# A change to a kernel

A Trainium2 kernel in Tile. Each change is traced through the code before it is run; then its result is given, and at the end why.

## The inputs

From the reference program:

~~~python
D_MODEL = 1024
BATCH = 1
SEQ = 1024
DEPTH = 1
D_FF = 2816
FFN_RES = 0.5
GLA_HEADS = 4
GLA_DK = 128
GLA_DV = 256
GLA_RANK = 16
GLA_TAU = 16.0
DN_HEADS = 8
DN_DK = 128
DN_DV = 128
CONV_K = 4
CHUNK = 64
EPS = 1e-6
GLA_QK = GLA_HEADS * GLA_DK
GLA_V = GLA_HEADS * GLA_DV
DN_QK = DN_HEADS * DN_DK
DN_V = DN_HEADS * DN_DV
IN_SIZES = (GLA_QK, GLA_QK, GLA_V, GLA_V, GLA_RANK,
            DN_QK, DN_QK, DN_V, DN_V, DN_HEADS, DN_HEADS,
            D_MODEL, D_MODEL)
D_IN = sum(IN_SIZES)
kernel_name = "macaron_gla_gdn_gated_merge"
_drawn_inputs = setup_inputs
def setup_inputs(seed: int = 0) -> dict:
    key = jax.random.key(seed)
    ks = jax.random.split(key, 24)
    L = DEPTH
    f32 = jnp.float32
    def dense(k, fan_in, shape):
        return jax.random.normal(k, shape, f32) * fan_in ** -0.5
    def gain(k, shape):
        return 1.0 + 0.02 * jax.random.normal(k, shape, f32)
    dt = jnp.exp(jax.random.uniform(ks[11], (L, DN_HEADS), f32, math.log(1e-3), math.log(1e-1)))
    return {
        "x": jax.random.normal(ks[0], (BATCH, SEQ, D_MODEL), f32),
        "ffn1_norm": gain(ks[1], (L, D_MODEL)),
        "ffn1_w_gate": dense(ks[2], D_MODEL, (L, D_MODEL, D_FF)),
        "ffn1_w_up": dense(ks[3], D_MODEL, (L, D_MODEL, D_FF)),
        "ffn1_w_down": dense(ks[4], D_FF, (L, D_FF, D_MODEL)),
        "mix_norm": gain(ks[5], (L, D_MODEL)),
        "w_in": dense(ks[6], D_MODEL, (L, D_MODEL, D_IN)),
        "w_gla_gate": dense(ks[7], GLA_RANK, (L, GLA_RANK, GLA_QK)),
        "b_gla_gate": 0.1 * jax.random.normal(ks[8], (L, GLA_QK), f32),
        "conv_w": dense(ks[9], CONV_K, (L, CONV_K, 2 * DN_QK + DN_V)),
        "dn_a_log": jnp.log(jax.random.uniform(ks[10], (L, DN_HEADS), f32, 1.0, 16.0)),
        "dn_dt_bias": dt + jnp.log(-jnp.expm1(-dt)),
        "gla_head_norm": gain(ks[12], (L, GLA_DV)),
        "dn_head_norm": gain(ks[13], (L, DN_DV)),
        "w_out": dense(ks[14], D_MODEL, (L, D_MODEL, D_MODEL)),
        "ffn2_norm": gain(ks[15], (L, D_MODEL)),
        "ffn2_w_gate": dense(ks[16], D_MODEL, (L, D_MODEL, D_FF)),
        "ffn2_w_up": dense(ks[17], D_MODEL, (L, D_MODEL, D_FF)),
        "ffn2_w_down": dense(ks[18], D_FF, (L, D_FF, D_MODEL)),
        "final_norm": gain(ks[19], (D_MODEL,)),
    }
def setup_inputs(seed=0):
    import zlib
    import numpy as np
    out = dict(_drawn_inputs(seed))
    spreads = {}
    factors = {'ffn1_norm': 5.222,
     'mix_norm': 3.413,
     'b_gla_gate': 4.49,
     'gla_head_norm': 31.164,
     'dn_head_norm': 28.932,
     'ffn2_norm': 21.067,
     'final_norm': 8.042}
    for name, (base, spread) in spreads.items():
        noise = np.random.default_rng([zlib.crc32(name.encode()), seed]).standard_normal(out[name].shape)
        drawn = base * np.exp(spread * noise) if base else spread * noise
        out[name] = __import__('jax').numpy.asarray(drawn.astype(out[name].dtype))
    for name, factor in factors.items():
        out[name] = (out[name] * factor).astype(out[name].dtype)
    return out
~~~

## The kernel

This version passes the check below. Parts that the changes do not touch are left out, as marked.

~~~python
from contextlib import ExitStack
import concourse.bass as bass
import concourse.tile as tile
from concourse import mybir
from concourse._compat import with_exitstack
F32 = mybir.dt.float32
F32R = mybir.dt.float32r
I32 = mybir.dt.int32
AF = mybir.ActivationFunctionType
ALU = mybir.AluOpType
PSUM = bass.MemoryType.PSUM
DRAM = bass.MemoryType.DRAM
P = 128
T = 1024
D = 1024
FF = 2816
KT = D // P
NF = FF // P
EPS = 1e-6
NEG = -1e30
NCH = T // P
QSQ = (EPS * P * P) ** 0.5
BLOCKS = [[0, 1], [2, 3, 4, 5], [6, 7, 8, 9], [10, 11, 12, 13], [14, 15, 16, 17], [18, 19, 20, 21]]
HALVES = ((0, 512), (512, 512))
FIRST = ((0, 256), (256, 256), (512, 512))
LAST = ((0, 512), (512, 256), (768, 256))
OBLOCKS = [[0, 1, 2, 3], [4, 5, 6, 7]]
C_ID, C_ONE, C_TRI, C_MIN, C_N = 0, 128, 256, 384, 512
P_F1, P_MX, P_F2, P_FN, P_GN, P_DN, P_BG, P_CW, P_AL, P_DT, P_N = (
    0, 8, 16, 24, 32, 34, 35, 39, 135, 136, 137)
SMALL = 0
U_DK, U_DQ, U_DV, U_GK, U_GQ, U_GV, U_GR, U_MA, U_DG, U_MB = (
    1, 9, 17, 25, 29, 33, 41, 49, 57, 65)
N_UNITS = 73
@with_exitstack
def tile_macaron_hybrid(
    ctx: ExitStack,
    tc: tile.TileContext,
    xT: bass.AP,
    cst: bass.AP,
    eye: bass.AP,
    par: bass.AP,
    wlr: bass.AP,
    g1: bass.AP,
    u1: bass.AP,
    d1: bass.AP,
    win: bass.AP,
    wout: bass.AP,
    g2: bass.AP,
    u2: bass.AP,
    d2: bass.AP,
    out: bass.AP,
):
    nc = tc.nc
    const = ctx.enter_context(tc.tile_pool(name="const", bufs=1))
    dram = ctx.enter_context(tc.tile_pool(name="dram", bufs=1, space=DRAM))
    xn = ctx.enter_context(tc.tile_pool(name="xn", bufs=1))
    wp = ctx.enter_context(tc.tile_pool(name="wp", bufs=4))
    nc.scalar.preload_act_table_set("sqrt_and_others")
    cs = const.tile([P, C_N], F32, name="cs")
    pr = const.tile([P, P_N], F32, name="pr")
    nc.scalar.dma_start(out=cs, in_=cst)
    nc.scalar.dma_start(out=pr, in_=par)
    epsb = const.tile([P, 1], F32, name="epsb")
    nc.vector.memset(epsb, EPS)
    def sqrt_table():
        tc.keep_in_program_order(nc.scalar.preload_act_table_set("sqrt_and_others"))
    ident = cs[:, C_ID:C_ID + P]
    ones = cs[:, C_ONE:C_ONE + P]
    tri = cs[:, C_TRI:C_TRI + P]
    minmask = cs[:, C_MIN:C_MIN + P]
    def load_unit(src):
        res = []
        for hf in range(2):
            raw = wp.tile([P, 512], F32, name="raw", tag="raw", bufs=2)
            nc.sync.dma_start(out=raw, in_=src[:, hf * 512:hf * 512 + 512])
            wh = wp.tile([P, 512], F32R, name="wh", tag="wh")
            wl = wp.tile([P, 512], F32R, name="wl", tag="wl")
            with tc.high_priority(offset=400):
                nc.scalar.copy(out=wh, in_=raw)
                nc.vector.tensor_sub(out=wl, in0=raw, in1=wh.bitcast(F32))
            res += [(wh[:, k * P:(k + 1) * P], wl[:, k * P:(k + 1) * P]) for k in range(4)]
        return res
    def split(src, hi, lo, eng=None):
        nc.scalar.copy(out=hi, in_=src)
        (eng or nc.vector).tensor_sub(out=lo, in0=src, in1=hi.bitcast(F32))
    def dense(ps, wcols, xs, m=P, segs=None):
        n = len(wcols)
        groups = [[g] for g in segs] if segs else [HALVES]
        for group in groups:
            for i in range(n):
                (wh, wl), (xh, xl) = wcols[i], xs[i]
                for a, (w, x) in enumerate(((wh, xl), (wl, xh), (wh, xh))):
                    for s0, sn in group:
                        sl = slice(s0, s0 + sn)
                        nc.tensor.matmul(out=ps[:m, sl], lhsT=w[:, :m], rhs=x[:, sl],
                                         start=(i == 0 and a == 0), stop=(i == n - 1 and a == 2))
    def dense_pair(items, xs, segs):
        for g in segs:
            for ps, w, m in items:
                dense(ps, w, xs, m, (g,))
    def rsqrt_newton(pool, v, n, tag, bufs=None):
        y = pool.tile([P, n], F32, name=tag, tag=tag, bufs=bufs)
        t = pool.tile([P, n], F32, name=tag + "q", tag=tag + "q", bufs=bufs)
        nc.scalar.activation(out=t, in_=v, func=AF.Ln)
        nc.scalar.activation(out=y, in_=t, func=AF.Exp, scale=-0.5)
        nc.scalar.activation(out=t, in_=y, func=AF.Square)
        nc.vector.scalar_tensor_tensor(out=t, in0=v, scalar=-0.5, in1=t, op0=ALU.mult, op1=ALU.mult)
        nc.vector.scalar_tensor_tensor(out=y, in0=t, scalar=1.5, in1=y, op0=ALU.add, op1=ALU.mult)
        return y
    def rms_rstd(h, seg, tp, pp):
        s0, sn = seg
        sl, nb = slice(s0, s0 + sn), sn // P
        accs = []
        for k in range(KT):
            sq = tp.tile([P, 512], F32, name="sq", tag="nacc" if k < 2 else "nsq", bufs=2)
            nc.scalar.activation(out=sq[:, :sn], in_=h[k][:, sl], func=AF.Square)
            if k < 2:
                accs.append(sq)
            else:
                eng = nc.gpsimd if k % 2 == 0 else nc.vector
                eng.tensor_add(out=accs[k % 2][:, :sn], in0=accs[k % 2][:, :sn], in1=sq[:, :sn])
        ps = pp.tile([P, T], F32, name="ps", tag="ps")
        for c in range(nb):
            for i in range(2):
                nc.tensor.matmul(out=ps[:, c * P:(c + 1) * P], lhsT=accs[i][:, c * P:(c + 1) * P], rhs=ones,
                                 start=(i == 0), stop=(i == 1))
        v, y, t = (tp.tile([P, 4], F32, name=n, tag=n, bufs=2)[:, :nb] for n in ("nv", "ny", "nt"))
        nc.scalar.activation(out=t, in_=ps[:, 0:sn:P], func=AF.Sqrt, scale=1.0 / D, bias=epsb)
        nc.vector.tensor_scalar(out=v, in0=ps[:, 0:sn:P], scalar1=1.0 / D, scalar2=EPS, op0=ALU.mult, op1=ALU.add)
        nc.vector.reciprocal(out=y, in_=t)
        nc.vector.tensor_mul(out=t, in0=y, in1=y)
        nc.vector.scalar_tensor_tensor(out=t, in0=t, scalar=-0.5, in1=v, op0=ALU.mult, op1=ALU.mult)
        nc.vector.scalar_tensor_tensor(out=y, in0=t, scalar=1.5, in1=y, op0=ALU.add, op1=ALU.mult)
        for c in range(nb):
            nc.tensor.matmul(out=ps[:, 512 + c * P:512 + (c + 1) * P], lhsT=y[:, c:c + 1].broadcast_to([P, P]),
                             rhs=ident, start=True, stop=True)
        return ps[:, 512:512 + sn]
    def norm_split(h, seg, wcol, res, tp, pp):
        s0, sn = seg
        sl = slice(s0, s0 + sn)
        y = rms_rstd(h, seg, tp, pp)
        for k in range(KT):
            if s0 == 0:
                res.append(new_x(k))
            n = tp.tile([P, 512], F32, name="n", tag="nx", bufs=3)[:, :sn]
            nc.vector.scalar_tensor_tensor(out=n, in0=h[k][:, sl], scalar=pr[:, wcol + k:wcol + k + 1], in1=y,
                                           op0=ALU.mult, op1=ALU.mult)
            split(n, res[k][0][:, sl], res[k][1][:, sl], nc.gpsimd if k % 2 else nc.vector)
    def new_x(k):
        return (xn.tile([P, T], F32R, name=f"xh{k}", tag=f"xh{k}"),
                xn.tile([P, T], F32R, name=f"xl{k}", tag=f"xl{k}"))
    def block_units(blocks):
        base, units = 0, []
        for b in blocks:
            nd = 8 // len(b)
            units.append([(base + i, i * nd, nd) for i in range(KT // nd)])
            base += KT // nd
        return units
    def accumulate(wd, units, acts, h, scale, ptile, seg=None):
        nb = len(acts)
        for ui, d0, nd in units:
            w = load_unit(wd[ui])
            for dd in range(nd):
                cols = [w[j * nd + dd] for j in range(nb)]
                hd = h[d0 + dd]
                ps = ptile()
                dense(ps, cols, acts, segs=seg and (seg,))
                sl = slice(seg[0], seg[0] + seg[1]) if seg else slice(0, T)
                with tc.high_priority(offset=600 if seg else 0):
                    nc.vector.scalar_tensor_tensor(out=hd[:, sl], in0=ps[:, sl], scalar=scale, in1=hd[:, sl],
                                                   op0=ALU.mult, op1=ALU.add)
    def ffn(h, xs, wg, wu, wd, tp, pp, first, last, after):
        units = block_units(BLOCKS)
        def ptile():
            return pp.tile([P, T], F32, name="ps", tag="ps")
        def gate_up(j):
            gps, ups = ptile(), ptile()
            if j == 0:
                dense_pair(((gps, load_unit(wg[j]), P), (ups, load_unit(wu[j]), P)), xs, first)
            else:
                dense(gps, load_unit(wg[j]), xs)
                dense(ups, load_unit(wu[j]), xs)
            s = tp.tile([P, T], F32, name="s", tag="s", bufs=2)
            nc.scalar.activation(out=s, in_=gps, func=AF.Silu)
            nc.vector.tensor_mul(out=s, in0=s, in1=ups)
            ah = tp.tile([P, T], F32R, name="ah", tag="ah", bufs=5)
            al = tp.tile([P, T], F32R, name="al", tag="al", bufs=5)
            split(s, ah, al)
            return ah, al
        prev = None
        for bi, b in enumerate(BLOCKS):
            acts = []
            for j in b:
                acts.append(gate_up(j))
                if prev is not None:
                    accumulate(wd, *prev, h, 0.5, ptile)
                    prev = None
            prev = (units[bi], acts)
        sqrt_table()
        for seg in last:
            accumulate(wd, *prev, h, 0.5, ptile, seg)
            after(seg)
    h_d = dram.tile([P, KT, T], F32, name="h_d")
    y_d = dram.tile([KT, P, T], F32, name="y_d")
    def pool(st, name, bufs=1, **kw):
        return st.enter_context(tc.tile_pool(name=name, bufs=bufs, reuse_waits="tile", **kw))
    def pools(st, i):
        return pool(st, f"t{i}"), pool(st, f"p{i}", 4, space=PSUM)
    with ExitStack() as st:
        hp = pool(st, "h1")
        tp, pp = pools(st, 1)
        ha = hp.tile([P, KT, T], F32, name="ha")
        h = [ha[:, k] for k in range(KT)]
        for s0, sn in FIRST:
            nc.sync.dma_start(out=ha[:, :, s0:s0 + sn], in_=xT[:, :, s0:s0 + sn].rearrange("k p t -> p k t"))
        xs, xs2 = [], []
        def between(seg):
            sl = slice(seg[0], seg[0] + seg[1])
            norm_split(h, seg, P_MX, xs2, tp, pp)
        for seg in FIRST:
            norm_split(h, seg, P_F1, xs, tp, pp)
        ffn(h, xs, g1, u1, d1, tp, pp, FIRST, HALVES, between)
        with tc.high_priority(offset=-4000):
            for k in range(KT):
                nc.gpsimd.dma_start(out=h_d[:, k], in_=ha[:, k])
    with ExitStack() as st:
        with ExitStack() as stm:
            ys, ha = mixer(stm, st, tc, pool, xs2, load_unit, dense, dense_pair, rsqrt_newton, split, new_x,
                           accumulate, block_units(OBLOCKS), dram, pr, ident, ones, tri, minmask, eye, wlr, win,
                           wout, y_d, h_d, sqrt_table)
        tp, pp = pools(st, 2)
        h = [ha[:, k] for k in range(KT)]
        xs = []
        for seg in HALVES:
            accumulate(wout, block_units(OBLOCKS)[1], ys[4:], h, 1.0,
                       lambda: pp.tile([P, T], F32, name="ps", tag="ps"), seg)
            norm_split(h, seg, P_F2, xs, tp, pp)
        def finish(seg):
            s0, sn = seg
            y = rms_rstd(h, seg, tp, pp)
            for k in range(KT):
                o = tp.tile([P, 512], F32, name="o", tag="nx", bufs=3)[:, :sn]
                nc.vector.scalar_tensor_tensor(out=o, in0=h[k][:, s0:s0 + sn], scalar=pr[:, P_FN + k:P_FN + k + 1],
                                               in1=y, op0=ALU.mult, op1=ALU.mult)
                (nc.sync if k % 2 else nc.scalar).dma_start(out=out[k, :, s0:s0 + sn], in_=o)
        ffn(h, xs, g2, u2, d2, tp, pp, HALVES, LAST, finish)
def mixer(st, sto, tc, pool, xs, load_unit, dense, dense_pair, rsqrt_newton, split, new_x, accumulate,
          ounits, dram, pr, ident, ones, tri, minmask, eye, wlr, win, wout, y_d, h_d, sqrt_table):
    nc = tc.nc
    stb = ExitStack()
    mb = pool(stb, "mb")
    mp = pool(st, "mp", side="right")
    sp = pool(st, "sp", 3, side="right")
    dp = pool(st, "dp", 2, space=PSUM)
    qp = pool(st, "qp", 4, space=PSUM)
    early = ("la", "lt2", "vtok", "kh", "oG", "kq0")
    inv_eng = nc.vector
    def big(tag, bufs=None, shape=None):
        return (mb if tag in early else mp).tile(shape or [P, T], F32, name=tag, tag=tag, bufs=bufs)
    def bank():
        return qp.tile([P, 512], F32, name="q", tag="q")
    def ptile():
        return dp.tile([P, T], F32, name="pd", tag="pd")
    first = []
    def project(u, m=P):
        if u == SMALL:
            items = ((ptile(), load_unit(win[u]), m), (ptile(), load_unit(win[U_DK]), P))
            dense_pair(items, xs, HALVES)
            first.append(items[1][0])
            return items[0][0]
        if u == U_DK:
            return first[0]
        ps = ptile()
        dense(ps, load_unit(win[u]), xs, m)
        return ps
    def v3(t, n=NCH):
        return t.rearrange("p (n i) -> p n i", n=n)
    ph = mp.tile([P, 99], F32, name="ph")
    nc.scalar.mul(out=ph[:, 0:96], in_=pr[:, P_CW:P_CW + 96], mul=0.5)
    nc.scalar.mul(out=ph[:, 96:99], in_=pr[:, P_GN:P_DN + 1], mul=0.25)
    n1 = mp.tile([P, T], F32, name="n1")
    n2 = mp.tile([64, NCH, 64], F32, name="n2")
    xb = mp.tile([P, T], F32, name="xb")
    yb = mp.tile([P, T], F32, name="yb")
    sc = mb.tile([P, 512], F32, name="sc")
    for t in (n1, xb, yb, sc):
        nc.gpsimd.memset(t, 0.0)
    def seg_scan(dst, src, one):
        for i in range(0, T, 64):
            nc.vector.tensor_tensor_scan(out=dst[:, i:i + 64], data0=one, data1=src[:, i:i + 64], initial=0.0,
                                         op0=ALU.mult, op1=ALU.add)
    ps = project(SMALL, 72)
    lr_d = dram.tile([96, T], F32, name="lr_d")
    sm = big("la")
    nc.gpsimd.memset(sm, 0.0)
    nc.scalar.copy(out=sm[0:16], in_=ps[0:16])
    for r in range(3):
        nc.sync.dma_start(out=lr_d[32 * r:32 * r + 32], in_=sm[0:32])
    gt = big("lt2")
    gtm = gt[64:72]
    pda = ps[64:72]
    nc.scalar.activation(out=sm[32:40], in_=ps[32:40], func=AF.Sigmoid)
    dtb = pr[64:72, P_DT:P_DT + 1]
    nea = mp.tile([P, 1], F32, name="nea")
    nc.scalar.activation(out=nea[64:72], in_=pr[64:72, P_AL:P_AL + 1], func=AF.Exp)
    nc.scalar.mul(out=nea[64:72], in_=nea[64:72], mul=-1.0)
    nc.scalar.activation(out=gtm, in_=pda, func=AF.Abs, bias=dtb)
    nc.scalar.activation(out=gtm, in_=gtm, func=AF.Exp, scale=-1.0)
    nc.scalar.activation(out=gtm, in_=gtm, func=AF.Ln, bias=1.0)
    nc.vector.tensor_scalar(out=sm[64:72], in0=pda, scalar1=dtb, scalar2=0.0, op0=ALU.add, op1=ALU.max)
    nc.vector.tensor_add(out=gtm, in0=gtm, in1=sm[64:72])
    nc.vector.tensor_scalar(out=gtm, in0=gtm, scalar1=nea[64:72], scalar2=None, op0=ALU.mult)
    seg_scan(sm[64:72], gtm, ones[64:72, :64])
    g_d = dram.tile([8, T], F32, name="g_d")
    nc.sync.dma_start(out=g_d, in_=sm[64:72])
    beta = mp.tile([P, 8, NCH], F32, name="beta")
    ngt = mp.tile([P, 8, NCH], F32, name="ngt")
    for b in range(2):
        q = bank()
        for n in range(4):
            c = (b * 4 + n) * P
            nc.tensor.transpose(out=q[:, n * P:(n + 1) * P], in_=sm[:, c:c + P], identity=ident)
        qv = q.rearrange("p (n r) -> p r n", n=4)
        nc.vector.tensor_copy(out=beta[:, :, b * 4:b * 4 + 4], in_=qv[:, 32:40, :])
        nc.vector.tensor_scalar(out=ngt[:, :, b * 4:b * 4 + 4], in0=qv[:, 64:72, :], scalar1=-1.0,
                                scalar2=None, op0=ALU.mult)
    def half():
        return sp.tile([P, 512], F32, name="h", tag="h", bufs=4)
    def q4(t):
        return t.rearrange("p (n i) -> p n i", n=4)
    def conv_silu(u, c0, put):
        ps = project(u)
        for hf in range(2):
            t0, t1 = hf * 512, hf * 512 + 512
            acc = big("acc", 2, [P, 512])
            with tc.high_priority(offset=400):
                nc.scalar.activation(out=acc, in_=ps[:, t0:t1], func=AF.Copy, scale=ph[:, c0 + 3:c0 + 4])
                for s in range(1, 4):
                    z = s if hf == 0 else 0
                    nc.vector.scalar_tensor_tensor(out=acc[:, z:], in0=ps[:, t0 + z - s:t1 - s],
                                                   scalar=ph[:, c0 + 3 - s:c0 + 4 - s],
                                                   in1=acc[:, z:], op0=ALU.mult, op1=ALU.add)
            sg = big("sig", 2, [P, 512])
            nc.scalar.activation(out=sg, in_=acc, func=AF.Tanh)
            put(hf, acc, sg)
    def out_rms(sq, scale, bias):
        q = bank()
        nc.tensor.matmul(out=q, lhsT=ones, rhs=sq, start=True, stop=True)
        v, t, y = half(), half(), half()
        nc.vector.tensor_scalar(out=v, in0=q, scalar1=scale, scalar2=bias, op0=ALU.mult, op1=ALU.add)
        nc.scalar.activation(out=t, in_=v, func=AF.Ln)
        nc.scalar.activation(out=y, in_=t, func=AF.Exp, scale=-0.5)
        nc.scalar.activation(out=t, in_=y, func=AF.Square)
        nc.vector.scalar_tensor_tensor(out=t, in0=v, scalar=-0.5, in1=t, op0=ALU.mult, op1=ALU.mult)
        nc.vector.scalar_tensor_tensor(out=y, in0=t, scalar=1.5, in1=y, op0=ALU.add, op1=ALU.mult)
        return y
    def gate(us, um):
        gl = big("gl", 1)
        for u in (us, um):
            ps = project(u)
            for hf in range(2):
                sl = slice(hf * 512, hf * 512 + 512)
                sg = big("sig", 2, [P, 512])
                with tc.high_priority(offset=400):
                    nc.scalar.activation(out=sg, in_=ps[:, sl], func=AF.Tanh, scale=0.5)
                    nc.vector.scalar_tensor_tensor(out=gl[:, sl], in0=sg, scalar=1.0,
                                                   in1=ps[:, sl] if u == us else gl[:, sl],
                                                   op0=ALU.add, op1=ALU.mult)
        return gl
    def delta_kq(h):
        kq = big(f"kq{h % 2}", 1, [P, NCH, 2, P])
        kT, qT = kq[:, :, 0, :], kq[:, :, 1, :]
        def put(a):
            def f(hf, acc, sg):
                nc.vector.scalar_tensor_tensor(out=kq[:, hf * 4:hf * 4 + 4, a, :], in0=q4(sg), scalar=1.0,
                                               in1=q4(acc), op0=ALU.add, op1=ALU.mult)
            return f
        conv_silu(U_DK + h, (8 + h) * 4, put(0))
        conv_silu(U_DQ + h, h * 4, put(1))
        qsq = big("qsq", 1)
        nc.scalar.activation(out=v3(qsq), in_=qT, func=AF.Square, scale=QSQ)
        return kq, qsq
    def delta_decay(h):
        gb = big("gb", 1)
        nc.sync.dma_start(out=gb, in_=g_d[h:h + 1, :].broadcast_to([P, T]))
        gb4 = gb.rearrange("p (n a i) -> p n a i", n=NCH, a=2)
        gla, glb = gb4[:, :, 0, 63], gb4[:, :, 1, 63]
        db = sp.tile([P, NCH, 2], F32, name="db", tag="db", bufs=2)
        nc.vector.tensor_copy(out=db, in_=ngt[:, h, :].unsqueeze(2).broadcast_to([P, NCH, 2]))
        nc.vector.tensor_add(out=db[0:64, :, 1], in0=db[0:64, :, 1], in1=gla[0:64])
        kdec = sp.tile([P, NCH], F32, name="kdec", tag="kdec", bufs=2)
        nc.vector.tensor_add(out=kdec, in0=db[:, :, 1], in1=glb)
        nc.scalar.activation(out=kdec, in_=kdec, func=AF.Exp)
        gl = sp.tile([P, NCH], F32, name="glast", tag="glast", bufs=2)
# ... lines 396 to 398 left out
        nc.vector.tensor_tensor(out=em.rearrange("p (m i) -> p m i", i=64),
                                in0=gb.rearrange("p (m i) -> p m i", i=64),
                                in1=db.rearrange("p n a -> p (n a)").unsqueeze(2).broadcast_to([P, 16, 64]),
                                op=ALU.add)
        nc.vector.tensor_tensor(out=v3(em), in0=v3(em), in1=minmask.unsqueeze(1).broadcast_to([P, NCH, P]),
                                op=ALU.min)
        nc.scalar.activation(out=em, in_=em, func=AF.Exp)
        gla_c = sp.tile([P, NCH], F32, name="glac", tag="glac", bufs=2)
# ... lines 407 to 411 left out
    def delta_prep(h, kq, kdec, em):
        kT = kq[:, :, 0, :]
        kst = big("kst", 1)
        ssk = sp.tile([P, NCH], F32, name="ssk", tag="ssk", bufs=2)
        for b in range(2):
# ... lines 417 to 419 left out
            for n in range(4):
                c = b * 4 + n
                jk = sp.tile([P, P], F32, name="jk", tag="jk", bufs=1)
# ... lines 423 to 428 left out
        cj = sp.tile([P, NCH], F32, name="cj", tag="cj", bufs=2)
# ... lines 430 to 448 left out
        l_d = dram.tile([32, 32, 32], F32, name=f"l_d{h}")
        x_d = dram.tile([2, 32, 32, 32], F32, name=f"x_d{h}")
# ... lines 451 to 462 left out
        for j in range(31):
            r, m = 31 - j, min(j + 1, 16)
            tmp = mp.tile([64, 256], F32, name="itmp", tag="itmp", bufs=1)
# ... lines 466 to 482 left out
    def delta_v(h, kq, gb, rs):
        vt = big("vt", 1)
        vt3 = v3(vt)
        def put_v(hf, acc, sg):
            nc.vector.scalar_tensor_tensor(out=acc, in0=sg, scalar=1.0, in1=acc, op0=ALU.add, op1=ALU.mult)
            q = bank()
            for n in range(4):
                nc.tensor.transpose(out=q[:, n * P:(n + 1) * P], in_=acc[:, n * P:(n + 1) * P], identity=ident)
            nc.vector.tensor_tensor(out=vt3[:, hf * 4:hf * 4 + 4, :], in0=q4(q),
                                    in1=rs[:, hf * 4:hf * 4 + 4].unsqueeze(2).broadcast_to([P, 4, P]), op=ALU.mult)
# ... lines 493 to 495 left out
    def delta_rec(kq, qsq, vt3, gl, kst, qk, cj):
# ... lines 497 to 500 left out
            def level(lhs, rhs):
                q = bank()
                for n in range(4):
                    c = slice(n * P, n * P + P)
                    nc.tensor.matmul(out=q[:, c], lhsT=lhs[:, c], rhs=rhs[:, c], start=True, stop=True)
                return q
# ... lines 507 to 520 left out
        S = None
        oT = big("oT", 1)
        for b in range(2):
            qo = bank()
            for n in range(4):
# ... lines 526 to 528 left out
                else:
                    q = bank()
                    nc.tensor.matmul(out=q[:, :P], lhsT=kT[:, c, :], rhs=S, start=True, stop=True)
                    r = sp.tile([P, P], F32, name="r", tag="r", bufs=2)
# ... lines 533 to 535 left out
                w = sp.tile([P, P], F32, name="w", tag="w", bufs=2)
# ... lines 537 to 541 left out
                if c < NCH - 1:
                    q = bank()
                    nc.tensor.matmul(out=q[:, :P], lhsT=kst3[:, c, :], rhs=w, start=True, stop=True)
                    s2 = sp.tile([P, P], F32, name="S", tag="S", bufs=2)
# ... lines 546 to 550 left out
                    S = s2
# ... lines 552 to 559 left out
    def gla_pre(h):
        la = big("la")
        tmp = big("lt2")
        bcol = pr[:, P_BG + h:P_BG + h + 1]
        wl = sp.tile([96, P], F32, name="wl", tag="wl", bufs=1)
        wr = sp.tile([96, P], F32R, name="wr", tag="wr", bufs=1)
        nc.sync.dma_start(out=wl, in_=wlr[:, h * P:(h + 1) * P])
        nc.scalar.copy(out=wr, in_=wl)
        nc.vector.tensor_sub(out=wr[64:96], in0=wl[64:96], in1=wr[64:96].bitcast(F32))
        for hf in range(2):
# ... lines 570 to 585 left out
        bl = sp.tile([P, 2, NCH], F32, name="bl", tag="bl", bufs=2)
        nc.vector.tensor_copy(out=bl, in_=b4[:, :, :, 63].rearrange("p n a -> p a n"))
        f = sp.tile([P, NCH], F32, name="f", tag="f", bufs=2)
# ... lines 589 to 597 left out
    def gla_rec(h, la, kt, f):
# ... lines 599 to 608 left out
        ps = project(U_GK + h)
        nc.vector.tensor_mul(out=kt, in0=kt, in1=ps)
        ps = project(U_GQ + h)
# ... lines 612 to 615 left out
        S = None
        for b in range(2):
# ... lines 618 to 636 left out
            for n in range(4):
# ... lines 638 to 645 left out
                if c < NCH - 1:
                    q = bank()
                    nc.tensor.matmul(out=q[:, :256], lhsT=kh3[:, n, :], rhs=vtok[:, c, :], start=True, stop=True)
                    s2 = sp.tile([P, 256], F32, name="Sg", tag="Sg", bufs=2)
# ... lines 650 to 654 left out
                    S = s2
# ... lines 656 to 667 left out
    done = set()
    ys = [None] * KT
# ... lines 670 to 712 left out
        ys[t] = new_x(t)
        for hf in range(2):
# ... lines 715 to 719 left out
    ha = pool(sto, "h2").tile([P, KT, T], F32, name="ha2")
# ... lines 721 to 725 left out
def _units(w):
    import numpy as np
    k, n = w.shape
    return np.ascontiguousarray(w.reshape(KT, P, n // P, P).transpose(2, 1, 0, 3)).reshape(n // P, P, KT * P)
def _down_units(w, blocks):
    import numpy as np
    w = w.reshape(-1, P, D)
    res = []
    for b in blocks:
        nd = 8 // len(b)
        blk = w[b[0]:b[-1] + 1].reshape(len(b), P, KT // nd, nd * P)
        res.append(blk.transpose(2, 1, 0, 3).reshape(KT // nd, P, 8 * P))
    return np.ascontiguousarray(np.concatenate(res))
def kernel(**inputs):
# ... lines 740 to 744 left out
    cst = np.zeros((P, C_N), f4)
# ... lines 746 to 750 left out
    eye = np.ascontiguousarray(np.broadcast_to(np.eye(32, dtype=f4).reshape(32, 2, 16).transpose(1, 0, 2)[:, None],
                                               (2, 32, 32, 16))).reshape(64, 32, 16)
# ... lines 753 to 769 left out
    win = _units(np.concatenate([small, dk, dq, dv, gk, gq, gv, gr, ma, dg, mb], axis=1))
    ins = {
        "xT": np.ascontiguousarray(a["x"][0].T).reshape(KT, P, T),
        "cst": cst, "eye": eye, "par": par,
        "wlr": np.tile(np.concatenate([a["w_gla_gate"][0], np.zeros((16, 512), f4)]), (3, 1)),
# ... lines 775 to 779 left out
    arrays, args = {}, []
    for n, v in ins.items():
        arrays[f"in_{n}"] = v
        args.append(nc.dram_tensor(f"in_{n}", v.shape, mybir.dt.from_np(v.dtype), kind="ExternalInput").ap())
    args.append(nc.dram_tensor("out", (KT, P, T), F32, kind="ExternalOutput").ap())
# ... lines 785 to 790 left out
~~~

## The check

Each version is built for the chip and then run in the instruction-level simulator with its race detector on. The run must end, and the outputs must be finite and agree with the reference within bounds. A version can fail by a data race, a semaphore race, a deadlock, NaN or inf, wrong values, a read of memory that it has not written, or a refusal by the build. The simulator fills memory that was never written with NaN and refuses most reads of bytes that still belong to an earlier tile. Tile gives a tile its slot at its first write; tiles of one tag take their slots in the order in which the code first writes them, while other ready work may be reordered; a deadlock over slots is found when the kernel is built.

## Change 1, to the kernel above

~~~diff
--- before.py
+++ after.py
@@ -20,7 +20,7 @@
 NEG = -1e30
 NCH = T // P
 QSQ = (EPS * P * P) ** 0.5
-BLOCKS = [[0, 1], [2, 3, 4, 5], [6, 7, 8, 9], [10, 11, 12, 13], [14, 15, 16, 17], [18, 19, 20, 21]]
+BLOCKS = [[j, j + 1] for j in range(0, 18, 2)] + [[18, 19, 20, 21]]
 HALVES = ((0, 512), (512, 512))
 FIRST = ((0, 256), (256, 256), (512, 512))
 LAST = ((0, 512), (512, 256), (768, 256))
@@ -57,9 +57,9 @@
     xn = ctx.enter_context(tc.tile_pool(name="xn", bufs=1))
     wp = ctx.enter_context(tc.tile_pool(name="wp", bufs=4))
     nc.scalar.preload_act_table_set("sqrt_and_others")
-    cs = const.tile([P, C_N], F32, name="cs")
+    cs = const.tile([P, C_TRI], F32, name="cs")
     pr = const.tile([P, P_N], F32, name="pr")
-    nc.scalar.dma_start(out=cs, in_=cst)
+    nc.scalar.dma_start(out=cs, in_=cst[:, :C_TRI])
     nc.scalar.dma_start(out=pr, in_=par)
     epsb = const.tile([P, 1], F32, name="epsb")
     nc.vector.memset(epsb, EPS)
@@ -67,23 +67,31 @@
         tc.keep_in_program_order(nc.scalar.preload_act_table_set("sqrt_and_others"))
     ident = cs[:, C_ID:C_ID + P]
     ones = cs[:, C_ONE:C_ONE + P]
-    tri = cs[:, C_TRI:C_TRI + P]
-    minmask = cs[:, C_MIN:C_MIN + P]
-    def load_unit(src):
+    def load_unit(src, keep=None):
         res = []
         for hf in range(2):
             raw = wp.tile([P, 512], F32, name="raw", tag="raw", bufs=2)
             nc.sync.dma_start(out=raw, in_=src[:, hf * 512:hf * 512 + 512])
-            wh = wp.tile([P, 512], F32R, name="wh", tag="wh")
-            wl = wp.tile([P, 512], F32R, name="wl", tag="wl")
+            if keep is None:
+                wh = wp.tile([P, 512], F32R, name="wh", tag="wh")
+                wl = wp.tile([P, 512], F32R, name="wl", tag="wl")
+            else:
+                wh, wl = keep[:, 0, hf], keep[:, 1, hf]
             with tc.high_priority(offset=400):
                 nc.scalar.copy(out=wh, in_=raw)
                 nc.vector.tensor_sub(out=wl, in0=raw, in1=wh.bitcast(F32))
             res += [(wh[:, k * P:(k + 1) * P], wl[:, k * P:(k + 1) * P]) for k in range(4)]
         return res
     def split(src, hi, lo, eng=None):
-        nc.scalar.copy(out=hi, in_=src)
-        (eng or nc.vector).tensor_sub(out=lo, in0=src, in1=hi.bitcast(F32))
+        a = nc.scalar.copy(out=hi, in_=src)
+        b = (eng or nc.vector).tensor_sub(out=lo, in0=src, in1=hi.bitcast(F32))
+        return a.ins, b.ins
+    def split_on(eng, src, hi, lo):
+        if eng is nc.vector:
+            split(src, hi, lo)
+        else:
+            eng.tensor_copy(out=hi, in_=src)
+            eng.tensor_sub(out=lo, in0=src, in1=hi.bitcast(F32))
     def dense(ps, wcols, xs, m=P, segs=None):
         n = len(wcols)
         groups = [[g] for g in segs] if segs else [HALVES]
@@ -95,8 +103,10 @@
                         sl = slice(s0, s0 + sn)
                         nc.tensor.matmul(out=ps[:m, sl], lhsT=w[:, :m], rhs=x[:, sl],
                                          start=(i == 0 and a == 0), stop=(i == n - 1 and a == 2))
-    def dense_pair(items, xs, segs):
+    def dense_pair(items, xs, segs, pre=None):
         for g in segs:
+            if pre:
+                pre(g)
             for ps, w, m in items:
                 dense(ps, w, xs, m, (g,))
     def rsqrt_newton(pool, v, n, tag, bufs=None):
@@ -113,29 +123,30 @@
         sl, nb = slice(s0, s0 + sn), sn // P
         accs = []
         for k in range(KT):
-            sq = tp.tile([P, 512], F32, name="sq", tag="nacc" if k < 2 else "nsq", bufs=2)
+            sq = tp("acc" if k < 2 else "sq")
             nc.scalar.activation(out=sq[:, :sn], in_=h[k][:, sl], func=AF.Square)
             if k < 2:
                 accs.append(sq)
             else:
-                eng = nc.gpsimd if k % 2 == 0 else nc.vector
+                eng = nc.gpsimd if k in (2, 4) else nc.vector
                 eng.tensor_add(out=accs[k % 2][:, :sn], in0=accs[k % 2][:, :sn], in1=sq[:, :sn])
-        ps = pp.tile([P, T], F32, name="ps", tag="ps")
+        vp = pp.tile([P, 512], F32, name="sb", tag="sb", bufs=4)
         for c in range(nb):
             for i in range(2):
-                nc.tensor.matmul(out=ps[:, c * P:(c + 1) * P], lhsT=accs[i][:, c * P:(c + 1) * P], rhs=ones,
+                nc.tensor.matmul(out=vp[:, c:c + 1], lhsT=accs[i][:, c * P:(c + 1) * P], rhs=ones[:, :1],
                                  start=(i == 0), stop=(i == 1))
-        v, y, t = (tp.tile([P, 4], F32, name=n, tag=n, bufs=2)[:, :nb] for n in ("nv", "ny", "nt"))
-        nc.scalar.activation(out=t, in_=ps[:, 0:sn:P], func=AF.Sqrt, scale=1.0 / D, bias=epsb)
-        nc.vector.tensor_scalar(out=v, in0=ps[:, 0:sn:P], scalar1=1.0 / D, scalar2=EPS, op0=ALU.mult, op1=ALU.add)
+        yp = pp.tile([P, 512], F32, name="sb", tag="sb", bufs=4)
+        v, y, t = (tp(n)[:, :nb] for n in ("nv", "ny", "nt"))
+        nc.scalar.activation(out=t, in_=vp[:, :nb], func=AF.Sqrt, scale=1.0 / D, bias=epsb)
+        nc.vector.tensor_scalar(out=v, in0=vp[:, :nb], scalar1=1.0 / D, scalar2=EPS, op0=ALU.mult, op1=ALU.add)
         nc.vector.reciprocal(out=y, in_=t)
         nc.vector.tensor_mul(out=t, in0=y, in1=y)
         nc.vector.scalar_tensor_tensor(out=t, in0=t, scalar=-0.5, in1=v, op0=ALU.mult, op1=ALU.mult)
         nc.vector.scalar_tensor_tensor(out=y, in0=t, scalar=1.5, in1=y, op0=ALU.add, op1=ALU.mult)
         for c in range(nb):
-            nc.tensor.matmul(out=ps[:, 512 + c * P:512 + (c + 1) * P], lhsT=y[:, c:c + 1].broadcast_to([P, P]),
+            nc.tensor.matmul(out=yp[:, c * P:(c + 1) * P], lhsT=y[:, c:c + 1].broadcast_to([P, P]),
                              rhs=ident, start=True, stop=True)
-        return ps[:, 512:512 + sn]
+        return yp[:, :sn]
     def norm_split(h, seg, wcol, res, tp, pp):
         s0, sn = seg
         sl = slice(s0, s0 + sn)
@@ -143,7 +154,7 @@
         for k in range(KT):
             if s0 == 0:
                 res.append(new_x(k))
-            n = tp.tile([P, 512], F32, name="n", tag="nx", bufs=3)[:, :sn]
+            n = tp("nx")[:, :sn]
             nc.vector.scalar_tensor_tensor(out=n, in0=h[k][:, sl], scalar=pr[:, wcol + k:wcol + k + 1], in1=y,
                                            op0=ALU.mult, op1=ALU.mult)
             split(n, res[k][0][:, sl], res[k][1][:, sl], nc.gpsimd if k % 2 else nc.vector)
@@ -157,10 +168,10 @@
             units.append([(base + i, i * nd, nd) for i in range(KT // nd)])
             base += KT // nd
         return units
-    def accumulate(wd, units, acts, h, scale, ptile, seg=None):
+    def accumulate(wd, units, acts, h, scale, ptile, seg=None, step=None, held=None):
         nb = len(acts)
-        for ui, d0, nd in units:
-            w = load_unit(wd[ui])
+        for i, (ui, d0, nd) in enumerate(units):
+            w = held[i] if held else load_unit(wd[ui])
             for dd in range(nd):
                 cols = [w[j * nd + dd] for j in range(nb)]
                 hd = h[d0 + dd]
@@ -170,43 +181,176 @@
                 with tc.high_priority(offset=600 if seg else 0):
                     nc.vector.scalar_tensor_tensor(out=hd[:, sl], in0=ps[:, sl], scalar=scale, in1=hd[:, sl],
                                                    op0=ALU.mult, op1=ALU.add)
-    def ffn(h, xs, wg, wu, wd, tp, pp, first, last, after):
+                if step:
+                    step(d0 + dd)
+    def hold(wd, units, tp):
+        return [load_unit(wd[ui], tp.tile([P, 2, 2, 512], F32R, name=n, tag=n))
+                for (ui, _, _), n in zip(units, ("t3h", "t3l", "t4h", "t4l"))]
+    def s_tile(tp):
+        return tp.tile([P, T], F32, name="s", tag="s", bufs=2)
+    def norm_space(tp):
+        w = [t[:, i * 512:i * 512 + 512] for t in (s_tile(tp), s_tile(tp)) for i in range(2)]
+        for n, b in (("sr", 4), ("wt", 2), ("e", 1), ("c12", 1), ("c21", 1)):
+            w += [tp.tile([P, 512], F32, name=n, tag=n, bufs=b) for _ in range(b)]
+        slots = {"acc": w[:4], "sq": w[4:8], "nx": w[8:]}
+        for n in ("nv", "ny", "nt"):
+            slots[n] = [tp.tile([P, 4], F32, name=n, tag=n, bufs=2) for _ in range(2)]
+        used = {}
+        def get(name):
+            i = used.get(name, 0)
+            used[name] = i + 1
+            return slots[name][i % len(slots[name])]
+        return get
+    def ffn(h, xs, wg, wu, wd, tp, pp, first, last, pre, after):
         units = block_units(BLOCKS)
         def ptile():
             return pp.tile([P, T], F32, name="ps", tag="ps")
+        def act_tiles():
+            return [tp.tile([P, T], F32R, name=n, tag=n, bufs=2) for n in ("ah", "al")]
         def gate_up(j):
             gps, ups = ptile(), ptile()
             if j == 0:
-                dense_pair(((gps, load_unit(wg[j]), P), (ups, load_unit(wu[j]), P)), xs, first)
+                dense_pair(((gps, load_unit(wg[j]), P), (ups, load_unit(wu[j]), P)), xs, first, pre)
             else:
                 dense(gps, load_unit(wg[j]), xs)
                 dense(ups, load_unit(wu[j]), xs)
-            s = tp.tile([P, T], F32, name="s", tag="s", bufs=2)
-            nc.scalar.activation(out=s, in_=gps, func=AF.Silu)
-            nc.vector.tensor_mul(out=s, in0=s, in1=ups)
-            ah = tp.tile([P, T], F32R, name="ah", tag="ah", bufs=5)
-            al = tp.tile([P, T], F32R, name="al", tag="al", bufs=5)
-            split(s, ah, al)
+            a = s_tile(tp)
+            ah, al = act_tiles()
+            nc.scalar.activation(out=a, in_=gps, func=AF.Silu)
+            nc.vector.tensor_mul(out=a, in0=a, in1=ups)
+            done[:] = split(a, ah, al)
             return ah, al
-        prev = None
-        for bi, b in enumerate(BLOCKS):
-            acts = []
-            for j in b:
-                acts.append(gate_up(j))
-                if prev is not None:
-                    accumulate(wd, *prev, h, 0.5, ptile)
-                    prev = None
-            prev = (units[bi], acts)
+        LO, HI = slice(0, 512), slice(512, 1024)
+        comb = {}
+        done = []
+        def sum_tiles():
+            for c in ("t1", "t3", "t4"):
+                comb[c] = [tp.tile([P, 4, 512], F32R, name=c + p, tag=c + p) for p in "hl"]
+        def sums_own():
+            sum_tiles()
+            for k in range(4):
+                def join(out, r, sl):
+                    nc.vector.tensor_add(out=out, in0=xs[r][0][:, sl].bitcast(F32), in1=xs[r][1][:, sl].bitcast(F32))
+                    return out
+                n11, n22 = (join(pp.tile([P, 512], F32, name="sb", tag="sb", bufs=4), k + r, sl)
+                            for r, sl in ((0, LO), (4, HI)))
+                for c, t, r, sl, b, op, eng in (("t3", "c12", 0, HI, n22, ALU.subtract, nc.gpsimd),
+                                                ("t1", "e", 0, LO, n22, ALU.add, nc.vector),
+                                                ("t4", "c21", 4, LO, n11, ALU.subtract, nc.vector)):
+                    v = join(tp.tile([P, 512], F32, name=t, tag=t), k + r, sl)
+                    nc.vector.tensor_tensor(out=v, in0=v, in1=b, op=op)
+                    split_on(eng, v, *(x[:, k] for x in comb[c]))
+        def sums_inplace(i, tmp):
+            k = i // 2
+            sl, ot, r, eng = ((HI, LO, k, nc.vector), (LO, HI, k + 4, nc.gpsimd))[i % 2]
+            hi, lo = xs[r][0][:, sl], xs[r][1][:, sl]
+            v = tmp[i % 2][:, (LO, HI)[k % 2]]
+            with tc.issue_after(done[0]), tc.issue_after(done[1]):
+                eng.tensor_add(out=v, in0=lo.bitcast(F32), in1=hi.bitcast(F32))
+                for t in xs[r]:
+                    eng.tensor_add(out=v, in0=v, in1=t[:, ot].bitcast(F32))
+                split_on(eng, v, hi, lo)
+        def strassen(u0, u1, out, mid=None, early=False):
+            srcs = ((u1, 1), (u0, 0), (u0, 1), (u1, 0))
+            a22, a11, a12, a21 = (tp.tile([P, 512], F32, name="sr", tag="sr", bufs=4) for _ in range(4))
+            for t, (u, hf) in zip((a22, a11, a12, a21), srcs):
+                nc.sync.dma_start(out=t, in_=u[:, hf * 512:hf * 512 + 512])
+            def tmp():
+                return tp.tile([P, 512], F32, name="wt", tag="wt", bufs=2)
+            def combine(o, a, b, op):
+                with tc.high_priority(offset=400):
+                    nc.gpsimd.tensor_tensor(out=o, in0=a, in1=b, op=op)
+                return o
+            def product(w, xpart):
+                ps = pp.tile([P, 512], F32, name="sb", tag="sb", bufs=4)
+                wh = wp.tile([P, 512], F32R, name="wh", tag="wh")
+                wl = wp.tile([P, 512], F32R, name="wl", tag="wl")
+                with tc.high_priority(offset=400):
+                    split(w, wh, wl)
+                for k in range(4):
+                    c = slice(k * P, k * P + P)
+                    xh, xl = xpart(k)
+                    for a, (p, q) in enumerate(((wh, xl), (wl, xh), (wh, xh))):
+                        nc.tensor.matmul(out=ps, lhsT=p[:, c], rhs=q, start=(k == 0 and a == 0),
+                                         stop=(k == 3 and a == 2))
+                return ps
+            def first(name, *args):
+                ps = product(*args)
+                t = tp.tile([P, 512], F32, name=name, tag=name)
+                with tc.high_priority(offset=400):
+                    nc.scalar.copy(out=t, in_=ps)
+                return t
+            def add(t, *args):
+                ps = product(*args)
+                with tc.high_priority(offset=400):
+                    nc.vector.tensor_add(out=t, in0=t, in1=ps)
+                return t
+            def part(r, sl):
+                return lambda k: [t[:, sl] for t in xs[r + k]]
+            def own(c):
+                return lambda k: [t[:, k] for t in comb[c]]
+            c12 = first("c12", combine(tmp(), a11, a12, ALU.add), part(4, HI))
+            c21 = first("c21", combine(tmp(), a21, a22, ALU.add), part(0, LO))
+            if mid and early:
+                mid()
+            e = first("e", combine(tmp(), a11, a22, ALU.add), own("t1"))
+            combine(e, e, c12, ALU.subtract)
+            combine(e, e, c21, ALU.subtract)
+            combine(a12, a12, a22, ALU.subtract)
+            combine(a21, a21, a11, ALU.subtract)
+            out(1, LO, add(c21, a22, own("t4")))
+            combine(c21, c21, e, ALU.add)
+            out(0, HI, add(c12, a11, own("t3")))
+            combine(c12, c12, e, ALU.add)
+            if mid and not early:
+                mid()
+            out(0, LO, add(c21, a12, part(4, LO)))
+            out(1, HI, add(c12, a21, part(0, HI)))
+        def gate_up2(j, mid, keep):
+            ss = [s_tile(tp), s_tile(tp)]
+            def put_gate(i, sl, c):
+                with tc.high_priority(offset=400):
+                    nc.scalar.activation(out=ss[i][:, sl], in_=c, func=AF.Silu)
+            strassen(wg[j], wg[j + 1], put_gate, mid and (lambda: mid(ss)), j == 2)
+            hs = []
+            def put_up(i, sl, c):
+                if not hs and keep:
+                    for n in ("t1h", "t1l"):
+                        t = tp.tile([P, 4, 512], F32R, name=n, tag=n).rearrange("p (j a) t -> p j (a t)", j=2)
+                        hs.append([t[:, k] for k in range(2)])
+                elif not hs:
+                    hs.extend(zip(act_tiles(), act_tiles()))
+                s = ss[i][:, sl]
+                with tc.high_priority(offset=400):
+                    nc.vector.tensor_mul(out=s, in0=s, in1=c)
+                    split(s, hs[0][i][:, sl], hs[1][i][:, sl])
+            strassen(wu[j], wu[j + 1], put_up)
+            return list(zip(*hs))
+        acts = [gate_up(0)]
+        sums_own()
+        acts.append(gate_up(1))
+        for bi, b in enumerate(BLOCKS[1:]):
+            prev, acts = (units[bi], acts), []
+            for j in b[::2]:
+                mid = None
+                if j == b[0]:
+                    def mid(tmp):
+                        step = (lambda i: sums_inplace(i, tmp)) if bi == 0 else None
+                        accumulate(wd, *prev, h, 0.5, ptile, step=step)
+                acts += gate_up2(j, mid, j == NF - 2)
+        prev = (units[-1], acts)
         sqrt_table()
+        ns = norm_space(tp)
+        held = hold(wd, prev[0], tp)
         for seg in last:
-            accumulate(wd, *prev, h, 0.5, ptile, seg)
-            after(seg)
+            accumulate(wd, *prev, h, 0.5, ptile, seg, held=held)
+            after(seg, ns)
     h_d = dram.tile([P, KT, T], F32, name="h_d")
     y_d = dram.tile([KT, P, T], F32, name="y_d")
     def pool(st, name, bufs=1, **kw):
         return st.enter_context(tc.tile_pool(name=name, bufs=bufs, reuse_waits="tile", **kw))
     def pools(st, i):
-        return pool(st, f"t{i}"), pool(st, f"p{i}", 4, space=PSUM)
+        return pool(st, f"t{i}"), pool(st, f"p{i}", 2, space=PSUM)
     with ExitStack() as st:
         hp = pool(st, "h1")
         tp, pp = pools(st, 1)
@@ -215,38 +359,43 @@
         for s0, sn in FIRST:
             nc.sync.dma_start(out=ha[:, :, s0:s0 + sn], in_=xT[:, :, s0:s0 + sn].rearrange("k p t -> p k t"))
         xs, xs2 = [], []
-        def between(seg):
-            sl = slice(seg[0], seg[0] + seg[1])
-            norm_split(h, seg, P_MX, xs2, tp, pp)
-        for seg in FIRST:
-            norm_split(h, seg, P_F1, xs, tp, pp)
-        ffn(h, xs, g1, u1, d1, tp, pp, FIRST, HALVES, between)
+        def between(seg, ns):
+            norm_split(h, seg, P_MX, xs2, ns, pp)
+        ns = norm_space(tp)
+        ffn(h, xs, g1, u1, d1, tp, pp, FIRST, HALVES, lambda seg: norm_split(h, seg, P_F1, xs, ns, pp), between)
         with tc.high_priority(offset=-4000):
             for k in range(KT):
                 nc.gpsimd.dma_start(out=h_d[:, k], in_=ha[:, k])
     with ExitStack() as st:
         with ExitStack() as stm:
             ys, ha = mixer(stm, st, tc, pool, xs2, load_unit, dense, dense_pair, rsqrt_newton, split, new_x,
-                           accumulate, block_units(OBLOCKS), dram, pr, ident, ones, tri, minmask, eye, wlr, win,
+                           accumulate, block_units(OBLOCKS), dram, pr, ident, ones, cst, eye, wlr, win,
                            wout, y_d, h_d, sqrt_table)
         tp, pp = pools(st, 2)
         h = [ha[:, k] for k in range(KT)]
         xs = []
+        ns = norm_space(tp)
+        units = block_units(OBLOCKS)[1]
+        held = hold(wout, units, tp)
         for seg in HALVES:
-            accumulate(wout, block_units(OBLOCKS)[1], ys[4:], h, 1.0,
-                       lambda: pp.tile([P, T], F32, name="ps", tag="ps"), seg)
-            norm_split(h, seg, P_F2, xs, tp, pp)
-        def finish(seg):
+            accumulate(wout, units, ys[4:], h, 1.0,
+                       lambda: pp.tile([P, T], F32, name="ps", tag="ps"), seg, held=held)
+            if seg[0] == 0:
+                norm_split(h, seg, P_F2, xs, ns, pp)
+        def begin(seg):
+            if seg[0]:
+                norm_split(h, seg, P_F2, xs, ns, pp)
+        def finish(seg, tp):
             s0, sn = seg
             y = rms_rstd(h, seg, tp, pp)
             for k in range(KT):
-                o = tp.tile([P, 512], F32, name="o", tag="nx", bufs=3)[:, :sn]
+                o = tp("nx")[:, :sn]
                 nc.vector.scalar_tensor_tensor(out=o, in0=h[k][:, s0:s0 + sn], scalar=pr[:, P_FN + k:P_FN + k + 1],
                                                in1=y, op0=ALU.mult, op1=ALU.mult)
                 (nc.sync if k % 2 else nc.scalar).dma_start(out=out[k, :, s0:s0 + sn], in_=o)
-        ffn(h, xs, g2, u2, d2, tp, pp, HALVES, LAST, finish)
+        ffn(h, xs, g2, u2, d2, tp, pp, HALVES, LAST, begin, finish)
 def mixer(st, sto, tc, pool, xs, load_unit, dense, dense_pair, rsqrt_newton, split, new_x, accumulate,
-          ounits, dram, pr, ident, ones, tri, minmask, eye, wlr, win, wout, y_d, h_d, sqrt_table):
+          ounits, dram, pr, ident, ones, cst, eye, wlr, win, wout, y_d, h_d, sqrt_table):
     nc = tc.nc
     stb = ExitStack()
     mb = pool(stb, "mb")
@@ -314,6 +463,9 @@
     seg_scan(sm[64:72], gtm, ones[64:72, :64])
     g_d = dram.tile([8, T], F32, name="g_d")
     nc.sync.dma_start(out=g_d, in_=sm[64:72])
+    masks = mp.tile([P, C_N - C_TRI], F32, name="masks")
+    nc.scalar.dma_start(out=masks, in_=cst[:, C_TRI:])
+    tri, minmask = masks[:, :P], masks[:, P:]
     beta = mp.tile([P, 8, NCH], F32, name="beta")
     ngt = mp.tile([P, 8, NCH], F32, name="ngt")
     for b in range(2):
~~~

### Trace

1. The hunks in order.
   - `BLOCKS` becomes nine pairs and one block of four.
   - `cs` shrinks to 256 columns, and the masks move to `masks` in `mp`.
   - `load_unit` gains `keep`, `split` returns its instructions, and `split_on` is new.
   - `dense_pair` gains `pre`.
   - `rms_rstd` and `norm_split` take a getter. PSUM tiles `vp` and `yp` use tag "sb" (4 bufs).
   - `accumulate` gains `step` and `held`. `hold`, `s_tile` and `norm_space` are new.
   - `ffn` becomes a Strassen product over pairs, with tags t1/t3/t4 (h, l), sr, wt, e, c12, c21, and ah/al cut to 2.
   - The PSUM pools drop to 2 bufs, and the callers and `mixer` arguments follow.

2. Blocks. The pairs give nd = 4 and 2 units each, so 9·2 = 18. The last block gives 4, for 22 in total. The old list gave 2 + 5·4 = 22. `_down_units` uses the same nd. Its call is left out in `kernel`.

3. PSUM: "ps" is 2 × 2 banks and "sb" is 4 × 1 bank, which makes 8. In `gate_up(0)`, `gps` and `ups` take both "ps" slots while `pre(g)` needs only "sb". Each norm takes two "sb" tiles, both free once the last `norm_split` read ends. No cycle arises.

4. SBUF in phase 1, bytes per partition.
   - const: 1024 + 548 + 4 = 1576. xn: 16·4096 = 65536. wp: 4096 + 8192 + 8192 = 20480. `ha`: 32768.
   - t1: s 8192, sr 8192, wt 4096, e/c12/c21 6144, ah/al 16384, six sum tiles 49152, and nv/ny/nt 96, total 92256.
   - The sum is 212616. The Trainium skill's SBUF page leaves about 208 KiB = 212992 after the descriptor scratch. Rounding the small tiles up to 32 bytes adds 128, giving 212744. About 248 bytes remain. Phase 2 has the same set with `h2`. The lines around the close of `mb` are left out.
   - In the mixer, `masks` adds 1024 and `cs` gives 1024 back.

5. Norm. Does `vp[:, c:c+1]` with `rhs=ones[:, :1]` keep earlier columns? Each c runs i = 0 (start) and i = 1 before the next c. The skill's PSUM page says a first matmul clears bits over the bank, not data, so finished columns survive. `vp[:, :nb]` is read only after those writes. `yp` is a separate bank and receives the transposed y through `ident`. The values match the old strided read.

6. Getter slots. `w` has 4 s halves, 4 sr, 2 wt, e, c12 and c21, so "nx" has 5 tiles. In one segment k = 0..7 cycles nx 0..4 then 0..2, and the ordering is tracked per tile. The s tile of `gate_up(0)` is first written after the third norm, whose reads are earlier in the code. Tags free in order.

7. Strassen algebra. A unit's halves give a11 = (u0,0), a12 = (u0,1), a21 = (u1,0), a22 = (u1,1), matching `srcs`. c12 = (a11+a12)·B22 = M5 and c21 = (a21+a22)·B11 = M2. t1 = B11 + B22 gives M1, and e = M1−M5−M2.
   - `out(1, LO)` = M2 + M4 with t4 = B21−B11. `out(0, HI)` = M5 + M3 with t3 = B12−B22.
   - c21 + e = M4+M1−M5, plus (a12−a22)(B21+B22), is C11. c12 + e = M3+M1−M2, plus (a21−a11)(B11+B12), is C22. All four are right, provided xs rows 4–7 LO and 0–3 HI hold the sums.

8. In-place sums. For i = 0: k = 0, HI of xs[0] becomes HI + LO. For i = 1: LO of xs[4] becomes LO + HI. For i = 7: xs[7]. `accumulate` for block [0,1] calls `step` for d = 0..7, so all eight are done. Could a later reader need originals? `gate_up(0)`, `gate_up(1)` and `sums_own` stand earlier. Later Strassen reads of B11 (0, LO) and B22 (4, HI) are untouched. The first reads of the sums follow `mid`, which runs early for j = 2. The temporaries `ss` are not yet written by `put_gate`. This closes.

9. Engine rules. Does GpSimd meet PSUM? In `sums_own` the operand `n22` goes to `nc.vector.tensor_tensor`; `split_on(nc.gpsimd, v, ...)` sees only SBUF `v`. `combine` uses SBUF tiles a, e, c. VectorE's `n11`/`n22` writes are fp32, and each later op has one PSUM input.

10. Slots through a pair. sr tiles are written a22, a11, a12, a21, and each dies after its last product. ah/al of the previous pair die in `mid`, inside the gate product, before `put_up` writes new ones. For j = 20, `keep` takes t1h/t1l. The first `put_up` is at `out(1, LO, ...)`, after the M1 product, which is the last t1 read, so the slot can free. Reshaping gives two [P,1024] rows per tile, 4·512 = 2·1024. No deadlock follows.

11. `hold` writes t3/t4 tiles [P,2,2,512], the same 8192 bytes as [P,4,512], after the last t3/t4 products. The last block has four units and four names. Phase 2's `wout` hold has `OBLOCKS` block 1, also four. Those tiles die before `sums_own` writes t3.

12. Phase 2: norm of segment 0 makes new xh4..xh7 while segment 1's accumulation still reads `ys[4:]`. Does this lock? The segment 1 products need "ps", held weights and `ys`, none of which the stalled norm holds; its `yp` is "sb" and its n tiles are already allocated. The products run first and free xh4. `begin` then normalises segment 1 before that segment's dense.

13. Names. `tri, minmask = masks[:, :P], masks[:, P:]` stands before every printed use and is loaded from `cst[:, C_TRI:]`. `done` is filled by `gate_up(1)` before `issue_after(done[0])`. `strassen`'s local `first` does not disturb `gate_up`'s. `units[bi]` indexes the previous block, since the loop starts at `BLOCKS[1:]`.

14. Forecast: no fault is found. The riskiest new access is the in-place overwrite of xs, closed by the untouched B11 and B22 halves and by `mid` preceding `part(4, LO)` and `part(0, HI)`. The residual doubt is the build, with very little SBUF left, and the rounding of the Strassen sums.

Verdict before the run: it passes the check (chance of passing: 79 in 100).

### Result

The version passed the check.

## Why change 1 passed

A near version deadlocked:

~~~text
DeadlockException: Deadlock detected!
Tile sr_16547 (needed by I-16551, InstDMACopy from kernel.py::239) is waiting for a slot of tag 'sr' (without tag= or offset=, a tile's tag is its name) of pool 't2' (bufs=4); all of that tag's slots are held by sr_16218, sr_16219, sr_16220, sr_16221.
Tile wh_15478 (needed by I-15480, InstTensorCopy from kernel.py::78) is waiting for a slot of tag 'wh' (without tag= or offset=, a tile's tag is its name) of pool 'wp' (bufs=4); all of that tag's slots are held by wh_15454, wh_15460, wh_15466, wh_15472.
[cut]
~~~

From that version to this one (the hunks that bear on the fault; 7 others are left out):

~~~diff
--- before.py
+++ after.py
@@ -68,11 +68,14 @@
     ident = cs[:, C_ID:C_ID + P]
     ones = cs[:, C_ONE:C_ONE + P]
-    def load_unit(src):
+    def load_unit(src, keep=None):
         res = []
         for hf in range(2):
             raw = wp.tile([P, 512], F32, name="raw", tag="raw", bufs=2)
             nc.sync.dma_start(out=raw, in_=src[:, hf * 512:hf * 512 + 512])
-            wh = wp.tile([P, 512], F32R, name="wh", tag="wh")
-            wl = wp.tile([P, 512], F32R, name="wl", tag="wl")
+            if keep is None:
+                wh = wp.tile([P, 512], F32R, name="wh", tag="wh")
+                wl = wp.tile([P, 512], F32R, name="wl", tag="wl")
+            else:
+                wh, wl = keep[:, 0, hf], keep[:, 1, hf]
             with tc.high_priority(offset=400):
                 nc.scalar.copy(out=wh, in_=raw)
@@ -159,8 +169,8 @@
             base += KT // nd
         return units
-    def accumulate(wd, units, acts, h, scale, ptile, seg=None, step=None):
+    def accumulate(wd, units, acts, h, scale, ptile, seg=None, step=None, held=None):
         nb = len(acts)
-        for ui, d0, nd in units:
-            w = load_unit(wd[ui])
+        for i, (ui, d0, nd) in enumerate(units):
+            w = held[i] if held else load_unit(wd[ui])
             for dd in range(nd):
                 cols = [w[j * nd + dd] for j in range(nb)]
@@ -174,7 +184,13 @@
                 if step:
                     step(d0 + dd)
+    def hold(wd, units, tp):
+        return [load_unit(wd[ui], tp.tile([P, 2, 2, 512], F32R, name=n, tag=n))
+                for (ui, _, _), n in zip(units, ("t3h", "t3l", "t4h", "t4l"))]
+    def s_tile(tp):
+        return tp.tile([P, T], F32, name="s", tag="s", bufs=2)
     def norm_space(tp):
-        wide = [tp.tile([P, 4, 512], F32R, name=n, tag=n).bitcast(F32) for n in ("t3h", "t3l", "t4h", "t4l")]
-        w = [w[:, i] for w in wide for i in range(4)]
+        w = [t[:, i * 512:i * 512 + 512] for t in (s_tile(tp), s_tile(tp)) for i in range(2)]
+        for n, b in (("sr", 4), ("wt", 2), ("e", 1), ("c12", 1), ("c21", 1)):
+            w += [tp.tile([P, 512], F32, name=n, tag=n, bufs=b) for _ in range(b)]
         slots = {"acc": w[:4], "sq": w[4:8], "nx": w[8:]}
         for n in ("nv", "ny", "nt"):
@@ -354,8 +376,14 @@
         xs = []
         ns = norm_space(tp)
+        units = block_units(OBLOCKS)[1]
+        held = hold(wout, units, tp)
+        for seg in HALVES:
+            accumulate(wout, units, ys[4:], h, 1.0,
+                       lambda: pp.tile([P, T], F32, name="ps", tag="ps"), seg, held=held)
+            if seg[0] == 0:
+                norm_split(h, seg, P_F2, xs, ns, pp)
         def begin(seg):
-            accumulate(wout, block_units(OBLOCKS)[1], ys[4:], h, 1.0,
-                       lambda: pp.tile([P, T], F32, name="ps", tag="ps"), seg)
-            norm_split(h, seg, P_F2, xs, ns, pp)
+            if seg[0]:
+                norm_split(h, seg, P_F2, xs, ns, pp)
         def finish(seg, tp):
             s0, sn = seg
~~~

The place most likely to break is `begin`, which runs through `pre(g)` inside `dense_pair`. By then `load_unit(wg[j])` and `load_unit(wu[j])` have been traced. Each takes two "wh" tiles, so 2 + 2 fills the four slots of `wp`. They stay held until `dense`, which needs the `xs` that `begin` makes.

In the near version `begin` first called `accumulate(wout, ...)`, which called `load_unit` and needed a fifth "wh". The message fits: `wh_15478` waits while `wh_15454`, `wh_15460`, `wh_15466` and `wh_15472` hold the tag. The copy at kernel.py::78 is, counted from the hunk header, the one in `load_unit`. That those four are the `wg` and `wu` halves is likely; the message does not name the sources. The "sr" wait in `t2` is likely a consequence.

The passing version runs `accumulate(wout, units, ys[4:], ..., held=held)` before `ffn`, with weights in the t3/t4 tiles of `hold`, and `begin` keeps only `norm_split`. Its PSUM tiles are "sb", so it also avoids asking for a third "ps" on the second half, when `gps` and `ups` hold both slots (not run alone). The kernel before the change likewise accumulated before `ffn`.

The rule, from the code and the message: a tag with all slots held cannot serve work that must precede their release.

On a chip. No chip run of this version is shown, and a pass in the simulator leaves that open.

The trace in hindsight. The forecast was right. Step 12 decided it, with step 3's "`pre(g)` needs only "sb"". Neither counts the "wh" slots filled before `pre(g)`, the shortage the near version met.

Step 4 is false in "Rounding the small tiles up to 32 bytes adds 128". `pr` 548 to 576 adds 28, `epsb` 4 to 32 adds 28, and six 16-byte tiles add 96: 152. The total is then 212768, where it wrote 212744, and less remains than its "about 248". The sum still fits. Step 6's "cycles nx 0..4 then 0..2" holds only for the first segment of a getter: `used` is kept between segments, so the next segment starts at nx 3; the ordering per tile is unaffected.

Step 2 leaves the `_down_units` call unseen and step 4 the close of `mb`. The pass settles the doubts about the build's space and about the rounding of the Strassen sums for the checked inputs.

To carry over. When work is moved into a callback that runs after weight loads but before the matmuls that free them, count the slots of every tag the callback needs against those already held, for PSUM and weight tags alike.
